# A change to a kernel

A Trainium2 kernel in Tile for eight cores. Each change is traced through the code before it is run; then its result is given, and at the end why.

## The inputs

From the reference program:

~~~python
D_MODEL = 1024
BATCH = 1
SEQ = 2048
DEPTH = 1
D_MIX = D_MODEL
D_HYENA = D_MIX // 2
D_POOL = D_MIX - D_HYENA
HYENA_ORDER = 2
SHORT_CONV = 3
FILTER_EMB = 33
FILTER_HIDDEN = 64
FILTER_INNER = 2
DECAY_TARGET = 1e-2
FAST_DECAY_PCT = 0.3
SLOW_DECAY_PCT = 1.5
POOL_WINDOWS = (2, 4, 8, 16)
N_POOL_GROUPS = len(POOL_WINDOWS)
POOL_GROUP = D_POOL // N_POOL_GROUPS
D_HY_STREAMS = (HYENA_ORDER + 1) * D_HYENA
D_IN_PROJ = D_HY_STREAMS + D_HYENA + 2 * D_POOL
DEEPNORM_ALPHA = (2.0 * DEPTH) ** 0.25
DEEPNORM_BETA = (8.0 * DEPTH) ** -0.25
LN_EPS = 1e-5
kernel_name = "hybrid_hyena_pool_adaln_deepnorm_encoder"
_drawn_inputs = setup_float32
def setup_float32(seed: int = 0) -> dict:
    key = jax.random.key(0)
    ks = jax.random.split(key, 21)
    f32 = jnp.float32
    def nrm(k, shape, scale):
        return jax.random.normal(k, shape, f32) * scale
    n = DEPTH
    return {
        "x": nrm(ks[0], (BATCH, SEQ, D_MODEL), 1.0),
        "c": nrm(ks[1], (BATCH, D_MODEL), 1.0),
        "w_ada": nrm(ks[2], (n, D_MODEL, 3 * D_MODEL), 0.5 * D_MODEL ** -0.5),
        "b_ada": nrm(ks[3], (n, 3 * D_MODEL), 0.02),
        "w_in": nrm(ks[4], (n, D_MODEL, D_IN_PROJ), D_MODEL ** -0.5),
        "b_in": nrm(ks[5], (n, D_IN_PROJ), 0.02),
        "conv_w": nrm(ks[6], (n, SHORT_CONV, D_HY_STREAMS), SHORT_CONV ** -0.5),
        "conv_b": nrm(ks[7], (n, D_HY_STREAMS), 0.02),
        "filt_w1": nrm(ks[8], (n, FILTER_EMB, FILTER_HIDDEN), FILTER_EMB ** -0.5),
        "filt_b1": nrm(ks[9], (n, FILTER_HIDDEN), 0.1),
        "filt_w_inner": nrm(ks[10], (n, FILTER_INNER, FILTER_HIDDEN, FILTER_HIDDEN), FILTER_HIDDEN ** -0.5),
        "filt_b_inner": nrm(ks[11], (n, FILTER_INNER, FILTER_HIDDEN), 0.1),
        "filt_w_out": nrm(ks[12], (n, FILTER_HIDDEN, HYENA_ORDER * 2 * D_HYENA),
                          FILTER_HIDDEN ** -0.5 * (SEQ / 8.0) ** -0.5),
        "filt_freq": 1.0 + nrm(ks[13], (n, FILTER_HIDDEN), 0.1),
        "hyena_bias": nrm(ks[14], (n, HYENA_ORDER, D_HYENA), 1.0),
        "pool_w": nrm(ks[15], (n, N_POOL_GROUPS, POOL_GROUP, POOL_GROUP), POOL_GROUP ** -0.5),
        "pool_scale": 1.0 + nrm(ks[16], (n, D_POOL), 0.1),
        "w_out": nrm(ks[17], (n, D_MIX, D_MODEL), D_MIX ** -0.5 * DEEPNORM_BETA),
        "b_out": nrm(ks[18], (n, D_MODEL), 0.02),
        "ln_g": 1.0 + nrm(ks[19], (n, D_MODEL), 0.05),
        "ln_b": nrm(ks[20], (n, D_MODEL), 0.02),
    }
def setup_float32(seed=0):
    import zlib
    import numpy as np
    out = dict(_drawn_inputs(seed))
    spreads = {}
    factors = {'b_in': 3.832, 'pool_scale': 8.0, 'b_out': 8.0, 'ln_b': 2.95}
    for name, (base, spread) in spreads.items():
        noise = np.random.default_rng([zlib.crc32(name.encode()), seed]).standard_normal(out[name].shape)
        drawn = base * np.exp(spread * noise) if base else spread * noise
        out[name] = jnp.asarray(drawn.astype(out[name].dtype))
    for name, factor in factors.items():
        out[name] = (out[name] * factor).astype(out[name].dtype)
    return out
def setup_inputs():
    return {k: jnp.asarray(v).astype(jnp.bfloat16) for k, v in setup_float32(0).items()}
~~~

## The kernel

This version passes the check below. Parts that the changes do not touch are left out, as marked.

~~~python
import math
from contextlib import ExitStack
import ml_dtypes
import numpy as np
import concourse.bass as bass
import concourse.tile as tile
from concourse import mybir
from concourse.libnrt import PhysicalAddress, get_dma_mask_from_physical, logical_to_physical_core_id
BF = mybir.dt.bfloat16
F32 = mybir.dt.float32
ACT = mybir.ActivationFunctionType
ALU = mybir.AluOpType
GROUPS = [list(range(8))]
L = 2048
N = 4096
MAGIC = 12582912.0
TWO_PI_DOWN = 6.283185
ALPHA = 2.0 ** 0.25
WINDOWS = (2, 4, 8, 16)
def input_shard_spec():
    cores = ("core_a", "core_b", "hbm")
    return {
        "w_ada": (None, None, cores),
        "b_ada": (None, cores),
        "hyena_bias": (None, None, cores),
        "pool_scale": (None, cores),
        "pool_w": (None, ("core_a", "core_b"), None, "hbm"),
    }
def _bf(a):
    return np.ascontiguousarray(np.asarray(a, dtype=np.float64).astype(np.float32).astype(ml_dtypes.bfloat16))
# ... lines 31 to 81 left out
    ct, st = c_.transpose(2, 0, 1), s_.transpose(2, 0, 1)
# ... lines 83 to 92 left out
        def block(ti, to, width):
            src = np.arange(128 * ti, 128 * ti + 128)[:, None]
            dst = to + np.arange(width)[None, :]
            m = ((src >= lo_[dst]) & (src < hi_[dst])) / (hi_[dst] - lo_[dst]).astype(np.float64)
            return m - (src == dst)
# ... lines 98 to 102 left out
_C = _constants()
def kernel(tc, ins, outs):
# ... lines 105 to 110 left out
    ET = mybir.EngineType
    with ExitStack() as es:
        pool = es.enter_context(tc.sbuf_pool(name="sb", bufs=1))
        pool2 = es.enter_context(tc.sbuf_pool(name="sb2", bufs=2))
        psA = es.enter_context(tc.psum_pool(name="psA", bufs=5))
        psB = es.enter_context(tc.psum_pool(name="psB", bufs=3))
        es.enter_context(tc.manual_schedule(engines={ET.SP, ET.Pool, ET.Activation, ET.PE, ET.DVE}))
        def ps(p=psA, dtype=F32):
            if dtype == BF:
                return p.tile([128, 1024], BF, tag="ps", name="psb")
            return p.tile([128, 512], F32, tag="ps", name="psf")
        def sb(shape, name, dtype=BF, tag=None):
            return pool.tile(shape, dtype, name=name, tag=tag or name)
        PADL = 2
        mats = sb([128, 1024], "mats")
        ID = mats[:, 0:128]
        FA = mats[:, 128:256]
        FU = mats[:, 256:512]
        AI = mats[:, 512:768]
# ... lines 130 to 151 left out
        def xtile(n):
            return xst[:, n, :]
        def load_x(n):
            for h in range(2):
                nc.sync.dma_start(out=xtile(n)[:, 512 * h:512 * h + 512], in_=x[0, 128 * n:128 * n + 128, 512 * h:512 * h + 512])
# ... lines 157 to 207 left out
        drA = nc.dram_tensor("drA", [2, 32, 4096], BF)
        zz = sb([128, 2, 1024], "zz", tag="zz")
        U = pool.tile([128, 8, 1024], BF, tag="bigA", name="U")
        Ug = pool.tile([128, 2, 8, 512], BF, tag="bigB", name="Ug")
        junk = sb([1, 2], "junk")
        uown = sb([128, 2, 8, 64], "uown", tag="yp")
        def xt_mm(n):
            px = ps(psA, BF)
            for k in range(8):
                nc.tensor.transpose(px[:, 128 * k:128 * k + 128], xtile(n)[:, 128 * k:128 * k + 128], ID)
            return px
        def xt_ev(n, px, act=False):
            d = U[:, :, 128 * n:128 * n + 128]
            s_ = px[:].rearrange("p (k t) -> p k t", k=8)
            if act:
                nc.scalar.copy(d, s_)
            else:
                nc.vector.tensor_copy(d, s_)
        def xt(n, act=False):
            xt_ev(n, xt_mm(n), act)
# ... lines 228 to 240 left out
        nc.vector.tensor_add(msend[:], pm[:, 0:3], bada[:])
        pf = ps(psB)
        for h in range(2):
            nc.tensor.matmul(pf[64 * h:64 * h + 64, 0:4], lhsT=frows[:], rhs=ID[0:4, 0:4], start=True, stop=True)
        fs = sb([128, 1], "fs", F32)
        nc.vector.tensor_scalar(out=fs[:], in0=pf[:, 0:1], scalar1=1.0 / (2 * math.pi), scalar2=None, op0=ALU.mult)
        fb = sb([128, 3], "fb", F32)
        nc.vector.tensor_scalar(out=fb[:], in0=pf[:, 1:4], scalar1=fs[:], scalar2=None, op0=ALU.mult)
        hsend = sb([64, 256], "hsend")
        modT = sb([128, 8, 3], "modT", F32)
# ... lines 251 to 258 left out
        def prep_scale(m, ks):
            for k in ks:
                nc.vector.tensor_scalar(out=wsm[:, k, 128 * m:128 * m + 128], in0=wsb[:, k, 128 * m:128 * m + 128],
                                        scalar1=sc1[:, k:k + 1], scalar2=None, op0=ALU.mult)
        def prep_bias(m):
            lo = 64 if m == 2 else 0
            pb = ps(psB)
            for k in range(8):
                nc.tensor.matmul(pb[lo:128, 0:1], lhsT=wsb[:, k, 128 * m + lo:128 * m + 128], rhs=shb[:, k:k + 1], start=(k == 0), stop=(k == 7))
            nc.vector.tensor_add(pbias[m][lo:128, :], pb[lo:128, 0:1], vecs[m][lo:128, 0:1])
            if m < 2:
                nc.vector.scalar_tensor_tensor(out=q1b[m][:], in0=pbias[m][:], scalar=vecs[m][:, 2:3], in1=vecs[m][:, 4:5], op0=ALU.mult, op1=ALU.add)
        def project(m, i, pj, ks):
            for k in ks:
                nc.tensor.matmul(pj[:], lhsT=wsm[:, k, 128 * m:128 * m + 128], rhs=U[:, k, 512 * i:512 * i + 512] if i < 2 else Ug[:, i - 2, :, 64 * k:64 * k + 64], start=(k == 0), stop=(k == 7))
        CUTS = (0, 510, 1022, 1534, 2048)
        def conv_ops(m, np_, p, q1, dst, i):
            v = vecs[m]
            lo, hi = CUTS[i], CUTS[i + 1]
            n = hi - lo
            sl = slice(512 * i, 512 * i + 512)
            ops = []
            if m:
                ops.append(lambda: nc.vector.tensor_scalar(out=q1[0:np_, sl], in0=p[0:np_, PADL + 512 * i:PADL + 512 * i + 512], scalar1=v[0:np_, 2:3],
                                                           scalar2=v[0:np_, 4:5], op0=ALU.mult, op1=ALU.add))
            t_ = {}
            def first():
                t_[0], t_[1] = (pool2.tile([128, 514], BF, name="cq%d" % q) for q in range(2))
                nc.vector.tensor_scalar(out=t_[0][0:np_, 0:n], in0=p[0:np_, PADL + lo - 1:PADL + hi - 1], scalar1=v[0:np_, 1:2], scalar2=None, op0=ALU.mult)
            ops.append(first)
            ops.append(lambda: nc.vector.tensor_scalar(out=t_[1][0:np_, 0:n], in0=p[0:np_, PADL + lo + 1:PADL + hi + 1], scalar1=v[0:np_, 3:4], scalar2=None, op0=ALU.mult))
            ops.append(lambda: nc.vector.tensor_add(t_[0][0:np_, 0:n], q1[0:np_, lo:hi], t_[0][0:np_, 0:n]))
            ops.append(lambda: nc.vector.tensor_add(dst[0:np_, lo:hi], t_[0][0:np_, 0:n], t_[1][0:np_, 0:n]))
            return ops
        def proj_vx(i):
            pj = ps(psB)
            project(0, i, pj, range(8))
            nc.scalar.activation(out=pA[:, PADL + 512 * i:PADL + 512 * i + 512], in_=pj[:], func=ACT.Identity, bias=pbias[0][:])
            if i < 3:
                nc.scalar.activation(out=q1A[:, 512 * i:512 * i + 512], in_=pj[:], func=ACT.Identity, scale=vecs[0][:, 2:3], bias=q1b[0][:])
            else:
                nc.vector.tensor_scalar(out=q1A[:, 512 * i:512 * i + 512], in0=pA[:, PADL + 512 * i:PADL + 512 * i + 512], scalar1=vecs[0][:, 2:3],
                                        scalar2=vecs[0][:, 4:5], op0=ALU.mult, op1=ALU.add)
        def conv_vx(i):
            for f in conv_ops(0, 128, pA, q1A, sA, i):
                f()
            if i:
                eng = nc.sync if i == 3 else nc.gpsimd
                lo, hi = (0, 960) if i == 1 else ((960, 1472) if i == 2 else (1472, 2048))
                for h in range(2):
                    eng.dma_start(
                        out=drA[h, lo // 64:hi // 64, :].rearrange("a (c b) -> c a b", b=64),
                        in_=sA[64 * h:64 * h + 64, lo:hi].rearrange("p (a b) -> p a b", b=64))
        kk = sb([128, 64, 64], "kk", tag="kkkim")
        wfog = wfo[:].rearrange("p o (g c) -> p c o g", c=2)
        def taps_mm(bb):
            pk = ps(psA)
            for b8 in range(8):
                b = 8 * bb + b8
                for c2 in range(2):
                    nc.tensor.matmul(pk[64 * c2:64 * c2 + 64, 64 * b8:64 * b8 + 64], lhsT=hE[:, b, :],
                                     rhs=wfog[:, c2, :, :], start=True, stop=True)
            return pk
        def taps_mul(bb, pk):
            nc.vector.tensor_mul(
                kk[:, :, 8 * bb:8 * bb + 8].rearrange("p (o g) b -> p b o g", o=2),
                pk[:].rearrange("p (b o g) -> p b o g", b=8, o=2),
                dec[:, 8 * bb:8 * bb + 8, :].unsqueeze(2).to_broadcast([128, 8, 2, 32]))
            if bb == 0:
                for c2 in range(2):
                    p0 = 64 * c2
                    nc.vector.tensor_add(
                        kk[p0:p0 + 1, :, 0], kk[p0:p0 + 1, :, 0],
                        hbias[p0:p0 + 1, :, :].rearrange("p o (g c) -> p c (o g)", c=2)[:, c2, :])
        gbc = sb([128, 1024], "gbc")
        def gate_rows(h):
            pgb = ps(psB)
            for i in range(4):
                k = 4 * h + i
                nc.tensor.matmul(pgb[:, 128 * i:128 * i + 128], lhsT=gateb[:, k:k + 1].to_broadcast([128, 128]), rhs=ID, start=True, stop=True)
            nc.scalar.copy(gbc[:, 512 * h:512 * h + 512], pgb[:])
        hprev = [None]
        def mlp_mm(layer):
            pp = ps(psB)
            if layer == 0:
                for h in range(2):
                    nc.tensor.matmul(pp[64 * h:64 * h + 64, 0:128], lhsT=w1[:], rhs=zt[:, 128 * h:128 * h + 128], start=True, stop=True)
            else:
                nc.tensor.matmul(pp[:, 0:128], lhsT=wi[:, layer - 1, :], rhs=hprev[0][:], start=True, stop=True)
            y = pool2.tile([128, 128], F32, name="mlpy")
            nc.scalar.activation(out=y[:], in_=pp[:, 0:128], func=ACT.Identity, scale=fs[:], bias=fb[:, layer:layer + 1])
            return y
        def mlp_sin(layer, y):
            r = pool2.tile([128, 128], F32, name="mlpr")
            nc.vector.tensor_scalar(out=r[:], in0=y[:], scalar1=MAGIC, scalar2=MAGIC, op0=ALU.add, op1=ALU.subtract)
            nc.vector.tensor_sub(r[:], y[:], r[:])
            if layer < 2:
                hprev[0] = pool2.tile([128, 128], BF, name="mlph")
                nc.scalar.activation(out=hprev[0][:], in_=r[:], func=ACT.Sin, scale=TWO_PI_DOWN)
            else:
                for h in range(2):
                    nc.scalar.activation(out=hsend[:].rearrange("p (b a) -> p b a", a=4)[:, :, 2 * h:2 * h + 2],
                                         in_=r[64 * h:64 * h + 64, :].rearrange("p (b a) -> p b a", a=2), func=ACT.Sin, scale=TWO_PI_DOWN)
        y_ = mlp_mm(0)
        px = ps(psA, BF)
        for k in range(8):
            nc.tensor.transpose(px[:, 128 * k:128 * k + 128], xown[:, 128 * k:128 * k + 128], ID)
# ... lines 366 to 372 left out
        x1 = xt_mm(1)
        hv = hrecv[:].rearrange("p r (b i) -> p r b i", i=4)
        bfm = sb([128, 32, 128], "bfm")
        bim = sb([128, 32, 128], "bim")
        xres = sb([128, 2, 1024], "xres")
        lng = sb([128, 1024], "lng")
        lnb = sb([128, 1024], "lnb")
        bob = sb([128, 1024], "bob")
        with tc.collective(replica_groups=GROUPS, shared_outs=[modT[:]], sems=1) as cc:
            cc.remote_dma_broadcast_einops(modT[:], msend[:], remote_sem=cc.sems[0], repeat="R p f -> S p R f")
            cc.wait_inc(cc.sems[0], 16, acquire=[modT[:]])
        nc.vector.tensor_scalar(out=sc1[:], in0=mod[:, 8:16], scalar1=1.0, scalar2=None, op0=ALU.add)
        nc.vector.tensor_copy(shb[:], mod[:, 0:8])
        nc.vector.tensor_copy(gateb[:], mod[:, 16:24])
# ... lines 387 to 409 left out
        xt(3, True)
        pv = ps(psB, BF)
        for m in range(3):
            nc.tensor.transpose(pv[:, 8 * m:8 * m + 6], vrows[:, 2 * m:2 * m + 2, :].rearrange("r s q -> r (s q)"), ID[0:6, 0:6])
        for m in range(3):
            nc.vector.tensor_copy(vecs[m][:], pv[:, 8 * m:8 * m + 6])
        prep_bias(0)
        xt(4)
        xt(5, True)
        proj_vx(0)
        nc.vector.tensor_copy(hE[0:64, :, 0:32].rearrange("p b (r i) -> p r b i", i=4), hv)
        nc.vector.tensor_copy(hE[64:128, ::-1, ::-1][:, :, 0:32].rearrange("p b (r i) -> p r b i", i=4), hv)
        xt(6)
        xt(7)
        pks = [taps_mm(bb) for bb in range(3)]
        proj_vx(1)
        for bb in range(3):
            taps_mul(bb, pks[bb])
        pks += [taps_mm(bb) for bb in (3, 4)]
        gate_rows(0)
        gate_rows(1)
        conv_vx(0)
        conv_vx(1)
        wo = sb([128, 8, 1024], "wo")
        proj_vx(2)
        taps_mul(3, pks[3])
        taps_mul(4, pks[4])
        pks += [taps_mm(bb) for bb in (5, 6, 7)]
        for k in range(8):
            nc.scalar.activation(out=wsm[:, k, 128:256], in_=wsb[:, k, 128:256], func=ACT.Identity, scale=sc1[:, k:k + 1])
        conv_vx(2)
        taps_mul(5, pks[5])
        taps_mul(6, pks[6])
        proj_vx(3)
        prep_bias(1)
        conv_vx(3)
        taps_mul(7, pks[7])
        for h in range(2):
            nc.sync.dma_start(out=zz[:, h, :], in_=drA[h, :, :].rearrange("a (c f) -> (a c) f", c=4))
        nc.sync.dma_start(out=bim[:, 16:32, :], in_=biv[:, 16:32, :])
        nc.sync.dma_start(out=wo[:, 4:8, :], in_=ins["w_out"][0, 512:1024, :].rearrange("(k p) n -> p k n", p=128))
        nc.sync.dma_start(out=wpin[:], in_=wv[:, :, 4, bass.ds((pid // 2) * 128, 128)])
        nc.sync.dma_start(out=pw[:], in_=ins["pool_w"].rearrange("o g c d -> (o g c) d"))
        nc.sync.dma_start(out=wsb[:, :, 320:384], in_=wv[:, :, 5, bass.ds(pid * 64, 64)])
        nc.sync.dma_start(out=wo[:, 0:4, :], in_=ins["w_out"][0, 0:512, :].rearrange("(k p) n -> p k n", p=128))
        nc.sync.dma_start(out=band[:], in_=cst["band"][bass.ds(pid // 2, 1), :, :].rearrange("o p f -> (o p) f"))
        nc.sync.dma_start(out=bob[:], in_=ins["b_out"].to_broadcast([128, 1024]))
        nc.sync.dma_start(out=xres[:], in_=x[0].rearrange("(j s p) d -> s p j d", j=2, s=8)[bass.ds(pid, 1), :, :, :].rearrange("s p j d -> (s p) j d"))
        for t_, nm in ((lng, "ln_g"), (lnb, "ln_b")):
            nc.sync.dma_start(out=t_[:], in_=ins[nm].to_broadcast([128, 1024]))
        gaf = sb([128, 32, 128], "gaf", tag="gafxr")
        kre = sb([128, 2, 32, 64], "kre", tag="hEkre")
        kim = sb([128, 2, 32, 64], "kim", tag="kkkim2")
        late = []
        latex = []
        pend = [0]
        seq = [0, 0]
        def post(n):
            while n > 0 and late:
                late.pop(0)()
                seq[1] += 1
                n -= 1
        def need(tok):
            while seq[1] < tok:
                post(1)
        def postx(n):
            while n > 0 and latex:
                tok, f = latex.pop(0)
                need(tok)
                f()
                n -= 1
        def psw(dtype=F32):
            while pend[0] >= 2:
                post(1)
            pend[0] += 1
            return ps(psB, dtype)
        def add(f):
            late.append(f)
            seq[0] += 1
            return seq[0]
        def evac(*fns):
            for f in fns[:-1]:
                add(f)
            def last():
                fns[-1]()
                pend[0] -= 1
            return add(last)
        tok = {}
        def cp(eng, d, s_):
            if eng == 0:
                return lambda: nc.vector.tensor_copy(d, s_)
            return lambda: nc.scalar.copy(d, s_)
        def spectrum_a(o):
            for q in range(4 * o, 4 * o + 4):
                pg = psw()
                for i in range(8):
                    og = 8 * q + i
                    for ri in range(2):
                        nc.tensor.matmul(pg[64 * ri:64 * ri + 64, 64 * i:64 * i + 64], lhsT=kk[:, og, :],
                                         rhs=FA[:, 64 * ri:64 * ri + 64], start=True, stop=True)
                tok["gaf%d" % o] = evac(cp(q % 2, gaf[:, :, 16 * q:16 * q + 16].rearrange("p k c -> p c k"), pg[:].rearrange("p (c k) -> p c k", k=32)))
                yield 0.45
        def spectrum_b(o):
            need(tok["gaf%d" % o])
            for q in range(4):
                pr = psw()
                for i in range(8):
                    k1 = 8 * q + i
                    nc.tensor.matmul(pr[:, 64 * i:64 * i + 64], lhsT=bfm[:, k1, :], rhs=gaf[:, k1, 64 * o:64 * o + 64], start=True, stop=True)
                kq = slice(8 * q, 8 * q + 8)
                prv = pr[:].rearrange("p (k c) -> p k c", c=64)
                evac(cp(q % 2, kre[0:64, o, kq, :], prv[0:64]), cp(q % 2, kim[64:128, o, kq, :], prv[64:128]))
                if q % 2:
                    k2q = slice(8 * q - 8, 8 * q + 8)
                    add(lambda k2q=k2q: nc.vector.tensor_copy(kre[64:128, o, k2q, :], kre[0:64, o, k2q, :]))
                    tok["spec%d" % o] = add(lambda k2q=k2q: nc.vector.tensor_scalar(out=kim[0:64, o, k2q, :], in0=kim[64:128, o, k2q, :], scalar1=-1.0, scalar2=None, op0=ALU.mult))
                yield 0.45
        def drain(g):
            for _ in g:
                post(1)
        sg = sb([64, 2048], "sg", tag="qA")
        G2T = sb([128, 16, 64], "G2T")
        wpT = sb([128, 8, 128], "wpT")
        pg2 = sb([128, 2052], "pg2", tag="pA")
        pgT = sb([128, 16, 128], "pgT", tag="sA")
        yp = sb([128, 16, 64], "yp", tag="yp")
        xr = sb([128, 2, 1024], "xr", F32, tag="gafxr")
        gob = sb([128, 1024], "gob", F32)
        def work_x2():
            for i in range(4):
                pj = psw()
                project(1, i, pj, range(4))
                yield 1.05
                project(1, i, pj, range(4, 8))
                sl = slice(512 * i, 512 * i + 512)
                t_ = evac(lambda sl=sl, i=i, pj=pj: nc.scalar.activation(out=pB[:, PADL + 512 * i:PADL + 512 * i + 512], in_=pj[0:64, :], func=ACT.Identity, bias=pbias[1][0:64, :]),
                     lambda sl=sl, i=i, pj=pj: nc.scalar.activation(out=sg[:, sl], in_=pj[64:128, :], func=ACT.Silu, bias=pbias[1][64:128, :]))
                lo, hi = CUTS[i], CUTS[i + 1]
                for f_ in conv_ops(1, 64, pB, q1B, sB, i) + [lambda lo=lo, hi=hi: nc.gpsimd.tensor_mul(sB[:, lo:hi], sB[:, lo:hi], sg[:, lo:hi])]:
                    latex.append((t_, f_))
                yield 1.05
        def scale_wo(ks):
            for k in ks:
                nc.gpsimd.tensor_mul(wo[:, k, :], wo[:, k, :], gbc[:])
        def work_g2():
            postx(len(latex))
            pgt = psw(BF)
            for i in range(16):
                nc.tensor.transpose(pgt[:, 64 * i:64 * i + 64], sB[:, 128 * i:128 * i + 128], ID[0:64, 0:64])
            tok["g2"] = evac(cp(1, G2T[:].rearrange("p i c -> p (i c)"), pgt[:]))
            yield 1.0
        def work_pool_w1():
            ppt = psw(BF)
            for k in range(8):
                nc.tensor.transpose(ppt[:, 128 * k:128 * k + 128], wpin[:, k, :], ID)
            tok["wpT"] = evac(cp(1, wpT[:].rearrange("p k d -> p (k d)"), ppt[:]))
            yield 0.6
        def work_pool_w2():
            need(tok["wpT"])
            prep_bias(2)
            pwe = psw()
            for k in range(8):
                nc.tensor.matmul(pwe[:, 64 * k:64 * k + 64], lhsT=wpT[:, k, :], rhs=pw[:], start=True, stop=True)
            s8 = sc1[:].unsqueeze(2).to_broadcast([128, 8, 64])
            evac(lambda: nc.vector.tensor_mul(wsm[:, :, 256:320], pwe[:].rearrange("p (k c) -> p k c", c=64), s8))
            tok["pw"] = add(lambda: nc.vector.tensor_mul(wsm[:, :, 320:384], wsb[:, :, 320:384], s8))
            yield 1.0
        def work_pool():
            need(tok["pw"])
            for i in range(4):
                pj = psw()
                project(2, i, pj, range(4))
                yield 1.05
                project(2, i, pj, range(4, 8))
                sl = slice(512 * i, 512 * i + 512)
                tok["pg2"] = evac(lambda sl=sl, pj=pj: nc.scalar.activation(out=pg2[0:64, sl], in_=pj[0:64, :], func=ACT.Identity, scale=vecs[2][0:64, 5:6]),
                     lambda sl=sl, pj=pj: nc.scalar.activation(out=pg2[64:128, sl], in_=pj[64:128, :], func=ACT.Silu, bias=pbias[2][64:128, :]))
                yield 1.05
        def work_pool_t():
            need(tok["pg2"])
            for h in range(2):
                ptt = psw(BF)
                for i in range(8):
                    nc.tensor.transpose(ptt[:, 128 * i:128 * i + 128], pg2[:, 128 * (8 * h + i):128 * (8 * h + i) + 128], ID)
                tok["pgT"] = evac(cp(0, pgT[:, 8 * h:8 * h + 8, :].rearrange("p i c -> p (i c)"), ptt[:]))
                yield 0.6
        def work_band():
            need(tok["pgT"])
            for h in range(2):
                pq = psw()
                a0, a1 = 8 * h, 8 * h + 8
                m0, m1 = max(a0, 1), min(a1, 15)
                B_ = [band[:, 128 * b:128 * b + 128] for b in range(5)]
                def mm(lo, hi, b, off, start, stop):
                    nc.tensor.matmul(pq[:, 64 * (lo - a0):64 * (hi - a0)], lhsT=B_[b], rhs=pgT[:, lo + off:hi + off, 0:64],
                                     start=start, stop=stop, skip_group_check=True)
                if h:
                    mm(a0, a1, 3, -1, True, False)
                    mm(15, 16, 2, 0, False, False)
                    mm(a0, m1, 4, 1, False, False)
                else:
                    mm(a0, a1, 4, 1, True, False)
                    mm(0, 1, 0, 0, False, False)
                    mm(m0, a1, 3, -1, False, False)
                mm(m0, m1, 1, 0, False, True)
                tok["yp"] = evac(lambda h=h, pq=pq: nc.vector.tensor_mul(yp[:, 8 * h:8 * h + 8, :], pq[:].rearrange("p (i c) -> p i c", c=64), pgT[:, 8 * h:8 * h + 8, 64:128]))
                yield 0.9
        def exchange(src, name):
            recv = sb([128, 2, 8, 64], name, tag="z1" if name == "yhr" else name)
            with tc.collective(replica_groups=GROUPS, shared_outs=[recv[:]], sems=1) as cc:
                cc.remote_dma_broadcast_einops(recv[:], src[:].rearrange("p (j s) c -> p j s c", j=2), remote_sem=cc.sems[0],
                                               rearrange="R p j S c -> S p j R c")
                cc.wait_inc(cc.sems[0], 16, acquire=[recv[:]])
            return recv
        def to_lhs(recv, name, p):
            yT = sb([128, 2, 4, 128], name)
            pt_ = ps(p, BF)
            for j in range(2):
                for k in range(4):
                    nc.tensor.transpose(pt_[:, 512 * j + 128 * k:512 * j + 128 * k + 128], recv[:, j, 2 * k:2 * k + 2, :].rearrange("p r c -> p (r c)"), ID)
                if j:
                    nc.vector.tensor_copy(yT[:, j, :, :], pt_[:, 512 * j:512 * j + 512])
                else:
                    nc.scalar.copy(yT[:, j, :, :], pt_[:, 512 * j:512 * j + 512])
            return yT
        def work_yp():
            need(tok["yp"])
            tok["ypr"] = exchange(yp, "ypr")
            scale_wo((1, 0))
            return
            yield
        work = []
        def fill(us):
            while us > 0 and work:
                try:
                    us -= next(work[0])
                except StopIteration:
                    work.pop(0)
        def call(f, *a):
            f(*a)
            return
            yield
        def long_conv(o, zin):
            ga = pool.tile([128, 32, 64], BF, name="ga", tag="zga")
            def stage_a(q):
                pa = ps()
                for i in range(4):
                    g = 4 * q + i
                    for ri in range(2):
                        nc.tensor.matmul(pa[64 * ri:64 * ri + 64, 128 * i:128 * i + 128], lhsT=zin[:, 64 * g:64 * g + 64],
                                         rhs=FU[:, 128 * ri:128 * ri + 128], start=True, stop=True)
                return pa
            def evac_a(q, pa):
                d = ga[:].rearrange("p k (c g) -> p g c k", c=4)[:, 4 * q:4 * q + 4, :, :]
                s_ = pa[:].rearrange("p (g c k) -> p g c k", c=4, k=32)
                if q % 2:
                    nc.vector.tensor_copy(d, s_)
                else:
                    nc.scalar.copy(d, s_)
# ... lines 669 to 671 left out
            postx(2)
            fill(1.1)
            Q = pool.tile([128, 64, 32], BF, name="Q")
            def stage_u(q):
                pu = ps()
                for i in range(8):
                    k1 = 8 * q + i
                    nc.tensor.matmul(pu[:, 64 * i:64 * i + 64], lhsT=bfm[:, k1, :], rhs=ga[:, k1, :], start=True, stop=True)
                us = pool2.tile([128, 512], BF, name="us")
                nc.scalar.copy(us[0:64, :], pu[64:128, :])
                nc.scalar.copy(us[64:128, :], pu[0:64, :])
                return pu, us
            def mult(q, u):
                p12 = pool2.tile([128, 1024], BF, name="p12", tag="mlph")
                nc.vector.tensor_mul(p12[:, 0:512], u[0][:], kre[:, o, 8 * q:8 * q + 8, :].rearrange("p k c -> p (k c)"))
                nc.vector.tensor_mul(p12[:, 512:1024], u[1][:], kim[:, o, 8 * q:8 * q + 8, :].rearrange("p k c -> p (k c)"))
                return p12
            def stage_q(q, p12):
                pq = ps()
                for i in range(8):
                    k1 = 8 * q + i
                    sl = slice(64 * i, 64 * i + 64)
                    nc.tensor.matmul(pq[:, sl], lhsT=bim[:, k1, :], rhs=p12[:, sl], start=True, stop=False)
                    nc.tensor.matmul(pq[:, sl], lhsT=bim[:, k1, :], rhs=p12[:, 512 + 64 * i:512 + 64 * i + 64], start=False, stop=True)
                return pq
            def evac_q(q, pq):
                d = Q[:, :, 8 * q:8 * q + 8].rearrange("p (g c) k -> p k c g", c=4)
                s_ = pq[:].rearrange("p (k c g) -> p k c g", c=4, g=16)
                if q % 2:
                    nc.vector.tensor_copy(d, s_)
                else:
                    nc.scalar.copy(d, s_)
            need(tok["spec%d" % o])
            u0 = stage_u(0)
            m0 = mult(0, u0)
            u1 = stage_u(1)
            post(2)
            fill(1.2)
            m1 = mult(1, u1)
            postx(2)
            pq0 = stage_q(0, m0)
            u2 = stage_u(2)
            evac_q(0, pq0)
            post(2)
            fill(1.0)
            m2 = mult(2, u2)
            postx(2)
            pq1 = stage_q(1, m1)
            u3 = stage_u(3)
            evac_q(1, pq1)
            post(2)
            fill(1.0)
            m3 = mult(3, u3)
            postx(2)
            pq2 = stage_q(2, m2)
            evac_q(2, pq2)
            post(2)
            fill(1.0)
            pq3 = stage_q(3, m3)
            evac_q(3, pq3)
            postx(3)
            fill(1.0)
            post(2)
            Qf = Q[:].rearrange("p c k -> p (c k)")
            R = pool.tile([128, 16, 2, 64], BF, name="R", tag="dR")
            for h in range(2):
                pr_ = ps(psA, BF)
                for i in range(8):
                    g = 8 * h + i
                    nc.tensor.transpose(pr_[:, 128 * i:128 * i + 128], Qf[:, 128 * g:128 * g + 128], ID)
                d = R[:, 8 * h:8 * h + 8, :, :].rearrange("p g r b -> p (g r b)")
                if h:
                    nc.scalar.copy(d, pr_[:])
                else:
                    nc.vector.tensor_copy(d, pr_[:])
            post(2)
            postx(2)
            fill(1.3)
            return R
        work += [work_x2(), work_pool_w1(), spectrum_a(1), work_pool_w2(), spectrum_b(1), work_pool(), work_pool_t(), work_band(), work_yp(), work_g2()]
        fill(3.0)
        post(2)
        drain(spectrum_a(0))
        fill(1.0)
        drain(spectrum_b(0))
        need(tok["spec0"])
        scale_wo((7, 6, 5, 4))
        nc.gpsimd.tensor_mul(gob[:], gbc[:], bob[:])
        scale_wo((3, 2))
        R = long_conv(0, zz[:, 0, :])
        z1 = sb([128, 1024], "z1")
        for h in range(2):
            py = ps()
            for ri in range(2):
                nc.tensor.matmul(py[:], lhsT=AI[:, 128 * ri:128 * ri + 128], rhs=R[:, 8 * h:8 * h + 8, ri, :],
                                 start=(ri == 0), stop=(ri == 1))
            nc.vector.tensor_mul(z1[:, 512 * h:512 * h + 512], py[:], zz[:, 1, 512 * h:512 * h + 512])
        post(2)
        postx(2)
        fill(1.2)
        print("LEFT1", len(work), len(late), len(latex))
        R = long_conv(1, z1)
        print("LEFT2", len(work), len(late), len(latex))
        fill(100.0)
        post(len(late))
        postx(len(latex))
        nc.scalar.activation(out=warm[:], in_=eps[:], func=ACT.Sqrt)
        y2 = sb([128, 16, 64], "y2", tag="wpT")
        for h in range(2):
            py = ps()
            for i in range(8):
                g = 8 * h + i
                for ri in range(2):
                    for par in range(2):
                        nc.tensor.matmul(py[64 * par:64 * par + 64, 64 * i:64 * i + 64], lhsT=R[:, g, ri, :],
                                         rhs=AI2[:, 128 * ri + 64 * par:128 * ri + 64 * par + 64],
                                         start=(ri == 0), stop=(ri == 1), skip_group_check=True)
            dv = y2[:].rearrange("p a (c g) -> p a g c", c=4)[:, :, 8 * h:8 * h + 8, :]
            gv = G2T[:].rearrange("p a (c g) -> p a g c", c=4)[:, :, 8 * h:8 * h + 8, :]
            nc.vector.tensor_mul(dv, py[:].rearrange("p (g c a) -> p a g c", g=8, c=4), gv)
        po = [[ps(psA if j else psB) for n in range(2)] for j in range(2)]
        def out_proj(j, n, yT, k0, first):
            for k in range(4):
                nc.tensor.matmul(po[j][n][:], lhsT=yT[:, j, k, :], rhs=wo[:, k0 + k, 512 * n:512 * n + 512],
                                 start=(first and k == 0), stop=(not first and k == 3), skip_group_check=True)
        yhr = exchange(y2, "yhr")
        ypT = to_lhs(tok["ypr"], "ypT", psA)
        for j in range(2):
            for n in range(2):
                out_proj(j, n, ypT, 4, True)
        for j in range(2):
            nc.vector.scalar_tensor_tensor(out=xr[:, j, :], in0=xres[:, j, :], scalar=ALPHA, in1=gob[:], op0=ALU.mult, op1=ALU.add)
        yhT = to_lhs(yhr, "yhT", psA)
        res = sb([128, 2, 1024], "res", tag="zz")
        CHUNKS = ((0, 0, 256), (0, 256, 512), (0, 512, 1024), (1, 0, 512), (1, 512, 1024))
        allr = [pool.tile([128, 8, 1024], BF, tag="big" + t_, name="allr" + t_) for t_ in "AB"]
        for j in range(2):
            for n in range(2):
                out_proj(j, n, yhT, 0, False)
        for j in range(2):
            s1 = sb([128, 2], f"s1{j}", F32)
            s2 = sb([128, 2], f"s2{j}", F32)
            for n in range(2):
                hv = xr[:, j, 512 * n:512 * n + 512]
                nc.vector.scalar_tensor_tensor(out=hv, in0=po[j][n][:], scalar=1.0, in1=hv, op0=ALU.mult, op1=ALU.add, accum_out=s1[:, n:n + 1])
                sq = pool2.tile([128, 512], BF, name="sq", tag="us")
                nc.scalar.activation(out=sq[:], in_=hv, func=ACT.Square, scale=1.0 / 32, accum_out=s2[:, n:n + 1])
            mu = sb([128, 1], f"mu{j}", F32)
            nc.vector.tensor_scalar(out=mu[:], in0=s1[:, 0:1], scalar1=s1[:, 1:2], scalar2=1.0 / 1024, op0=ALU.add, op1=ALU.mult)
            mu2 = sb([128, 1], f"mu2{j}", F32)
            nc.vector.tensor_mul(mu2[:], mu[:], mu[:])
            var = sb([128, 1], f"var{j}", F32)
            nc.vector.tensor_scalar(out=var[:], in0=s2[:, 0:1], scalar1=s2[:, 1:2], scalar2=mu2[:], op0=ALU.add, op1=ALU.subtract)
            rs = sb([128, 1], f"rs{j}", F32)
            nc.scalar.activation(out=rs[:], in_=var[:], func=ACT.Sqrt, bias=eps[:])
            nc.vector.reciprocal(rs[:], rs[:])
            nm = sb([128, 1], f"nm{j}", F32)
            nc.vector.scalar_tensor_tensor(out=nm[:], in0=mu[:], scalar=-1.0, in1=rs[:], op0=ALU.mult, op1=ALU.mult)
            for jj, c0, c1 in CHUNKS:
                if jj != j:
                    continue
                sl = slice(c0, c1)
                nrm = pool2.tile([128, 512], BF, name="nrm")
                nv = nrm[:, 0:c1 - c0]
                nc.scalar.activation(out=nv, in_=xr[:, j, sl], func=ACT.Identity, scale=rs[:], bias=nm[:])
                nc.vector.tensor_mul(nv, nv, lng[:, sl])
                nc.vector.tensor_add(res[:, j, sl], nv, lnb[:, sl])
        with tc.collective(replica_groups=GROUPS, shared_outs=[allr[0][:], allr[1][:]], sems=len(CHUNKS)) as cc:
            for arm in tc.SwitchCoreId([ET.Pool], n=256):
                base = arm.logical - arm.logical % 8
                dst = logical_to_physical_core_id(base, arm.node_id_4, trn_type="TRN2")
                pa = PhysicalAddress.from_phys(dst, node_id=arm.node_id_4)
                mask = get_dma_mask_from_physical(arm.pa.phys, dst)
                rk = arm.logical % 8
                for ci, (j, c0, c1) in enumerate(CHUNKS):
                    cc.remote_dma(allr[j][:, rk, c0:c1], res[:, j, c0:c1], remote_sem=cc.sems[ci], pid=pa.pnc, routing_id=pa.rid, dma_engine_mask=mask)
                if rk == 0:
                    n_inc = sum(bin(get_dma_mask_from_physical(
                        logical_to_physical_core_id(base + r, arm.node_id_4, trn_type="TRN2"), dst)).count("1") for r in range(8))
                    for ci, (j, c0, c1) in enumerate(CHUNKS):
                        cc.wait_inc(cc.sems[ci], n_inc, acquire=[allr[j][:, :, c0:c1]])
        ov = out[0].rearrange("(j r p) d -> j p r d", j=2, r=8)
        with tc.If(pid == 0):
            for j, c0, c1 in CHUNKS:
                nc.sync.dma_start(out=ov[j, :, :, c0:c1], in_=allr[j][:, :, c0:c1])
~~~

## The check

Each version is built for the chip and then run in the instruction-level simulator with its race detector on. The run must end, and the outputs must be finite and agree with the reference within bounds. A version can fail by a data race, a semaphore race, a deadlock, NaN or inf, wrong values, a read of memory that it has not written, or a refusal by the build. The simulator fills memory that was never written with NaN and refuses most reads of bytes that still belong to an earlier tile. Tile gives a tile its slot at its first write; tiles of one tag take their slots in the order in which the code first writes them, while other ready work may be reordered; a deadlock over slots is found when the kernel is built.

## Change 1, to the kernel above

~~~diff
--- before.py
+++ after.py
@@ -332,7 +332,7 @@
                         hbias[p0:p0 + 1, :, :].rearrange("p o (g c) -> p c (o g)", c=2)[:, c2, :])
         gbc = sb([128, 1024], "gbc")
         def gate_rows(h):
-            pgb = ps(psB)
+            pgb = ps(psA)
             for i in range(4):
                 k = 4 * h + i
                 nc.tensor.matmul(pgb[:, 128 * i:128 * i + 128], lhsT=gateb[:, k:k + 1].to_broadcast([128, 128]), rhs=ID, start=True, stop=True)
@@ -426,8 +426,6 @@
         for bb in range(3):
             taps_mul(bb, pks[bb])
         pks += [taps_mm(bb) for bb in (3, 4)]
-        gate_rows(0)
-        gate_rows(1)
         conv_vx(0)
         conv_vx(1)
         wo = sb([128, 8, 1024], "wo")
@@ -442,6 +440,8 @@
         taps_mul(6, pks[6])
         proj_vx(3)
         prep_bias(1)
+        gate_rows(0)
+        gate_rows(1)
         conv_vx(3)
         taps_mul(7, pks[7])
         for h in range(2):
@@ -522,7 +522,7 @@
                 if q % 2:
                     k2q = slice(8 * q - 8, 8 * q + 8)
                     add(lambda k2q=k2q: nc.vector.tensor_copy(kre[64:128, o, k2q, :], kre[0:64, o, k2q, :]))
-                    tok["spec%d" % o] = add(lambda k2q=k2q: nc.vector.tensor_scalar(out=kim[0:64, o, k2q, :], in0=kim[64:128, o, k2q, :], scalar1=-1.0, scalar2=None, op0=ALU.mult))
+                    tok["spec%d%d" % (o, q)] = add(lambda k2q=k2q: nc.vector.tensor_scalar(out=kim[0:64, o, k2q, :], in0=kim[64:128, o, k2q, :], scalar1=-1.0, scalar2=None, op0=ALU.mult))
                 yield 0.45
         def drain(g):
             for _ in g:
@@ -639,16 +639,14 @@
             return
             yield
         work = []
+        credit = [0.0]
         def fill(us):
-            while us > 0 and work:
-                try:
-                    us -= next(work[0])
-                except StopIteration:
-                    work.pop(0)
-        def call(f, *a):
-            f(*a)
-            return
-            yield
+            credit[0] += us
+            while credit[0] > 0.2 and work:
+                credit[0] -= next(work.pop(0), 0.0)
+        def weave(*items):
+            for g_, n in items:
+                work.extend([g_] * n)
         def long_conv(o, zin):
             ga = pool.tile([128, 32, 64], BF, name="ga", tag="zga")
             def stage_a(q):
@@ -701,36 +699,38 @@
                     nc.vector.tensor_copy(d, s_)
                 else:
                     nc.scalar.copy(d, s_)
-            need(tok["spec%d" % o])
+            while "spec%d3" % o not in tok:
+                fill(0.3)
+            need(tok["spec%d3" % o])
             u0 = stage_u(0)
             m0 = mult(0, u0)
             u1 = stage_u(1)
             post(2)
-            fill(1.2)
+            fill(1.4)
             m1 = mult(1, u1)
             postx(2)
             pq0 = stage_q(0, m0)
             u2 = stage_u(2)
             evac_q(0, pq0)
             post(2)
-            fill(1.0)
+            fill(1.3)
             m2 = mult(2, u2)
             postx(2)
             pq1 = stage_q(1, m1)
             u3 = stage_u(3)
             evac_q(1, pq1)
             post(2)
-            fill(1.0)
+            fill(1.3)
             m3 = mult(3, u3)
             postx(2)
             pq2 = stage_q(2, m2)
             evac_q(2, pq2)
             post(2)
-            fill(1.0)
+            fill(1.3)
             pq3 = stage_q(3, m3)
             evac_q(3, pq3)
             postx(3)
-            fill(1.0)
+            fill(1.3)
             post(2)
             Qf = Q[:].rearrange("p c k -> p (c k)")
             R = pool.tile([128, 16, 2, 64], BF, name="R", tag="dR")
@@ -748,13 +748,16 @@
             postx(2)
             fill(1.3)
             return R
-        work += [work_x2(), work_pool_w1(), spectrum_a(1), work_pool_w2(), spectrum_b(1), work_pool(), work_pool_t(), work_band(), work_yp(), work_g2()]
+        gx, sa, sb_, gp = work_x2(), spectrum_a(1), spectrum_b(1), work_pool()
+        weave((gx, 4), (sa, 1), (gx, 1), (sa, 1), (gx, 1), (work_pool_w1(), 2), (sa, 1), (gx, 1), (sa, 1), (gx, 1),
+              (work_pool_w2(), 2), (gp, 1), (sb_, 1), (gp, 1), (sb_, 1), (gp, 1), (sb_, 1), (gp, 1), (sb_, 1), (gp, 4),
+              (gp, 1), (gx, 1), (sa, 1), (sb_, 1), (work_pool_t(), 3), (work_band(), 3), (work_yp(), 1), (work_g2(), 2))
         fill(3.0)
         post(2)
         drain(spectrum_a(0))
         fill(1.0)
         drain(spectrum_b(0))
-        need(tok["spec0"])
+        need(tok["spec03"])
         scale_wo((7, 6, 5, 4))
         nc.gpsimd.tensor_mul(gob[:], gbc[:], bob[:])
         scale_wo((3, 2))
@@ -769,10 +772,10 @@
         post(2)
         postx(2)
         fill(1.2)
-        print("LEFT1", len(work), len(late), len(latex))
+        print("LEFT1", len(work), len(late), len(latex), credit)
         R = long_conv(1, z1)
-        print("LEFT2", len(work), len(late), len(latex))
-        fill(100.0)
+        print("LEFT2", len(work), len(late), len(latex), credit)
+        fill(200.0)
         post(len(late))
         postx(len(latex))
         nc.scalar.activation(out=warm[:], in_=eps[:], func=ACT.Sqrt)
@@ -808,34 +811,51 @@
         for j in range(2):
             for n in range(2):
                 out_proj(j, n, yhT, 0, False)
-        for j in range(2):
-            s1 = sb([128, 2], f"s1{j}", F32)
-            s2 = sb([128, 2], f"s2{j}", F32)
-            for n in range(2):
-                hv = xr[:, j, 512 * n:512 * n + 512]
-                nc.vector.scalar_tensor_tensor(out=hv, in0=po[j][n][:], scalar=1.0, in1=hv, op0=ALU.mult, op1=ALU.add, accum_out=s1[:, n:n + 1])
-                sq = pool2.tile([128, 512], BF, name="sq", tag="us")
-                nc.scalar.activation(out=sq[:], in_=hv, func=ACT.Square, scale=1.0 / 32, accum_out=s2[:, n:n + 1])
-            mu = sb([128, 1], f"mu{j}", F32)
+        st = [[sb([128, n_], f"st{j}{i}", F32) for i, n_ in enumerate((2, 2, 1, 1, 1, 1, 1))] for j in range(2)]
+        def ln_add(j, n):
+            hv = xr[:, j, 512 * n:512 * n + 512]
+            nc.vector.scalar_tensor_tensor(out=hv, in0=po[j][n][:], scalar=1.0, in1=hv, op0=ALU.mult, op1=ALU.add, accum_out=st[j][0][:, n:n + 1])
+        def ln_sq(j, n):
+            sq = pool2.tile([128, 512], BF, name="sq", tag="us")
+            nc.scalar.activation(out=sq[:], in_=xr[:, j, 512 * n:512 * n + 512], func=ACT.Square, scale=1.0 / 32, accum_out=st[j][1][:, n:n + 1])
+        def ln_mu(j):
+            s1, s2, mu, mu2, var, rs, nm = st[j]
             nc.vector.tensor_scalar(out=mu[:], in0=s1[:, 0:1], scalar1=s1[:, 1:2], scalar2=1.0 / 1024, op0=ALU.add, op1=ALU.mult)
-            mu2 = sb([128, 1], f"mu2{j}", F32)
             nc.vector.tensor_mul(mu2[:], mu[:], mu[:])
-            var = sb([128, 1], f"var{j}", F32)
+        def ln_var(j):
+            s1, s2, mu, mu2, var, rs, nm = st[j]
             nc.vector.tensor_scalar(out=var[:], in0=s2[:, 0:1], scalar1=s2[:, 1:2], scalar2=mu2[:], op0=ALU.add, op1=ALU.subtract)
-            rs = sb([128, 1], f"rs{j}", F32)
             nc.scalar.activation(out=rs[:], in_=var[:], func=ACT.Sqrt, bias=eps[:])
             nc.vector.reciprocal(rs[:], rs[:])
-            nm = sb([128, 1], f"nm{j}", F32)
             nc.vector.scalar_tensor_tensor(out=nm[:], in0=mu[:], scalar=-1.0, in1=rs[:], op0=ALU.mult, op1=ALU.mult)
-            for jj, c0, c1 in CHUNKS:
-                if jj != j:
-                    continue
-                sl = slice(c0, c1)
-                nrm = pool2.tile([128, 512], BF, name="nrm")
-                nv = nrm[:, 0:c1 - c0]
-                nc.scalar.activation(out=nv, in_=xr[:, j, sl], func=ACT.Identity, scale=rs[:], bias=nm[:])
-                nc.vector.tensor_mul(nv, nv, lng[:, sl])
-                nc.vector.tensor_add(res[:, j, sl], nv, lnb[:, sl])
+        def ln_act(j, c0, c1):
+            nrm = pool2.tile([128, 512], BF, name="nrm")
+            nc.scalar.activation(out=nrm[:, 0:c1 - c0], in_=xr[:, j, c0:c1], func=ACT.Identity, scale=st[j][5][:], bias=st[j][6][:])
+            return nrm
+        def ln_out(j, c0, c1, nrm):
+            nv = nrm[:, 0:c1 - c0]
+            nc.vector.tensor_mul(nv, nv, lng[:, c0:c1])
+            nc.vector.tensor_add(res[:, j, c0:c1], nv, lnb[:, c0:c1])
+        ln_add(0, 0)
+        ln_sq(0, 0)
+        ln_add(0, 1)
+        ln_sq(0, 1)
+        ln_mu(0)
+        ln_add(1, 0)
+        ln_var(0)
+        n0 = ln_act(0, 0, 256)
+        n1 = ln_act(0, 256, 512)
+        ln_add(1, 1)
+        ln_out(0, 0, 256, n0)
+        ln_out(0, 256, 512, n1)
+        n2 = ln_act(0, 512, 1024)
+        ln_sq(1, 0)
+        ln_sq(1, 1)
+        ln_mu(1)
+        ln_out(0, 512, 1024, n2)
+        ln_var(1)
+        for c0 in (0, 512):
+            ln_out(1, c0, c0 + 512, ln_act(1, c0, c0 + 512))
         with tc.collective(replica_groups=GROUPS, shared_outs=[allr[0][:], allr[1][:]], sems=len(CHUNKS)) as cc:
             for arm in tc.SwitchCoreId([ET.Pool], n=256):
                 base = arm.logical - arm.logical % 8
~~~

### Trace

1. Hunks in order.
 - `gate_rows` takes `ps(psA)` instead of `psB`, and both calls move behind `prep_bias(1)`.
 - `tok["spec%d"]` becomes `tok["spec%d%d" % (o, q)]`.
 - `fill` becomes a credit counter that pops one list entry per `next`; `call` goes and `weave` comes.
 - `long_conv` gets a `while` on `spec%d3` and larger fills.
 - The work list becomes an interleave of generators.
 - `need(tok["spec03"])` replaces the old key, the prints change, and `fill(200.0)` ends the list.
 - The layer norm becomes `ln_*` helpers with `st` tiles, reordered over DVE and ACT.

2. `gate_rows` and slots: psA has five. At the new place `taps_mm` 5, 6 and 7 have been emitted, and `taps_mul(5)` and `taps_mul(6)` come before. Only `pks[7]` and the two `pgb` tiles can still be waiting, so three banks of five. Each `pgb` is emptied by `nc.scalar.copy(gbc[...])`, with no dependence on the later `taps_mul(7)`. The four 128-column matmuls each use `start=True`; the Trainium skill's PSUM page says this clears bits and not data, and nothing accumulates there, so the earlier column blocks survive.

3. Who reads `gbc`? `scale_wo` and the `gob` multiply on Pool, all after `drain(spectrum_b(0))`, plus `work_yp`. `gateb` is written right after the first collective. Writer still precedes readers in the code, and Tile sees both tiles.

4. Spec keys: the `add` sits under `if q % 2`, so q=1 makes `spec01` and q=3 makes `spec03`; for o=1, `spec11` and `spec13`. Readers ask for `spec03` and `"spec%d3" % o`. Those keys exist once q=3 has run, and waiting for the q=3 token covers all earlier `late` entries, since `late` is first in, first out. No printed line reads the old key.

5. Entries against yields.
 - `work_x2`: eight yields; entries 4+1+1+1+1, then one closing entry.
 - `spectrum_a(1)`: four yields; entries 1+1+1+1, one closing.
 - `spectrum_b(1)`: four and one closing.
 - `work_pool`: eight; 1+1+1+1+4, one closing.
 - `work_pool_w1`, `work_pool_w2`: one yield, two entries each. `work_pool_t`, `work_band`: two yields, three entries. `work_g2`: one, two entries.
 - `work_yp`: its `return` stands before the `yield`, so one `next` runs the whole body, and the default 0.0 absorbs the stop.
 No generator is cut short, and none calls `fill` on itself.

6. Token order along the list: `wpT` is set by `work_pool_w1`, ahead of `work_pool_w2`; `pw` by `work_pool_w2`, ahead of `gp`; `gaf1` reaches its last value at the fourth `sa`, ahead of the first `sb_`; `pg2`, `pgT` and `yp` follow in sequence. `work_g2` runs `postx(len(latex))` after all eight `gx` steps. No `KeyError` and no early token.

7. Can `psw` spin for ever? `while pend[0] >= 2: post(1)` spins if both pending tiles are half-projected, because such a tile has no `late` entry. `gx` is half open after its 1st, 3rd, 5th and 7th entries; `gp` likewise. All eight `gx` entries precede `gp`, so at most one tile is half open. Middle trip: `gx` entry 5 opens tile T (pend at most 2), `sa` entry 2 posts until pend is 1 and takes T+1, and `gx` entry 6 queues T's evacuation. `work_pool_w1` then posts `sa`'s copy first and T's later. The loop ends.

8. PSUM slots while a tile is half open: `fill(3.0)` runs credit 3.0, 1.95, 0.9, -0.15, so three `gx` steps and i=1 half open when `drain(spectrum_a(0))` asks for four tiles. The old loop also stopped after three steps (1.95, 0.9, -0.15), and the same four requests followed. At each request at most two tiles are live, so of three slots one has its evacuation already emitted. With `gp` entry 1 open, `sb_` takes a second slot; before `sb_` entry 2 the posts empty the first `sb_` tile. `prep_bias(2)` calls `ps(psB)` without counting, but pend is at most 2 there, none is half open, and its `tensor_add` follows at once. Three slots suffice, without a circle over engines.

9. Accumulation split by other matmuls: `project(..., range(4))` starts, another generator's matmuls go to their own tile, then `range(4, 8)` continues with `start=False`. The PSUM page limits a start's clearing to its own 2 KiB bank, and every `ps` tile is a full bank of 2048 bytes. The partial sum is kept.

10. Loop in `long_conv`: each `fill(0.3)` adds credit, so a negative balance recovers and entries get popped until `sb_` has run q=3. For o=0 the key is present beforehand. Spectrum 1 writes `gaf` columns 64 to 127 and `kre[:, 1]`, `kim[:, 1]`, which convolution 0 does not read. Lines 669 to 671 are left out; whether they name `call` cannot be seen, and no printed line does.

11. End of the list: all remaining yields sum to far less than 200, so `fill(200.0)` empties `work`; `post(len(late))` and `postx(len(latex))` follow. Hence `G2T`, `tok["ypr"]` and the last readers of `U`, `Ug` and `wpT` are emitted before `y2` and `allr` reuse the tags. `xr` on `gafxr` comes after every `gaf` read.

12. Layer norm data: the tuple `(2, 2, 1, 1, 1, 1, 1)` unpacks as s1, s2, mu, mu2, var, rs, nm; `st[j][5]` is rs and `st[j][6]` is nm. Names `st00` to `st16` are distinct, with sizes equal to the removed tiles. Both `ln_add`s of a half precede `ln_mu`, both `ln_sq`s precede `ln_var`. The arithmetic and the operands are those removed. The five `ln_out` ranges equal `CHUNKS`, so `res` is fully written.

13. Could the two `nrm` slots lock DVE against ACT? ACT order: squares of half 0, square root, n0, n1, n2, squares of half 1, square root, two more. DVE order: adds and statistics of half 0 with add (1,0) between, add (1,1), out n0, out n1, mu of half 1, out n2, var of half 1, outs. n2 needs n0 released: out n0 waits only for ACT n0, already ahead. The next half-1 tile needs n1, then n2 released; both outs precede var of half 1 on DVE, or wait on nothing later than n2. `sq` is only written by ACT, so its two slots recycle. No cycle.

14. Weighing: the riskiest new accesses are the half-open projections sharing psB with interleaved generators. They close on the ordering of all `gx` entries before `gp` and on `while pend[0] >= 2`. The `nrm` rotation closes on `ln_out(0, 0, 256, n0)` standing before `n2`'s needs. The remaining doubt lies in the unseen lines of `long_conv`. The expectation is that the version passes.

Verdict before the run: it passes the check (chance of passing: 88 in 100).

### Result

The version passed the check.

## Why change 1 passed

A near version read memory that it had not written, or went out of bounds:

~~~text
concourse.bass_interp.WorkerFailure: Worker process crashed during simulation: 1 (exit code 1), 2 (exit code 1), 3 (exit code 1), 4 (exit code 1), 5 (exit code 1), 6 (exit code 1), 7 (exit code 1), 8 (exit code 1)
Worker 1 raised RuntimeError: Attempt to read data for sbuf tensor kre_694 (id: 84) accessed memory that's potentially conflicting with
- hE_127 (line 123, id: 25)
(The other workers' errors are in this exception's `raised`, and on stderr.)
~~~

From that version to this one:

~~~diff
--- before.py
+++ after.py
@@ -523,5 +523,5 @@
                     k2q = slice(8 * q - 8, 8 * q + 8)
                     add(lambda k2q=k2q: nc.vector.tensor_copy(kre[64:128, o, k2q, :], kre[0:64, o, k2q, :]))
-                    tok["spec%d" % o] = add(lambda k2q=k2q: nc.vector.tensor_scalar(out=kim[0:64, o, k2q, :], in0=kim[64:128, o, k2q, :], scalar1=-1.0, scalar2=None, op0=ALU.mult))
+                    tok["spec%d%d" % (o, q)] = add(lambda k2q=k2q: nc.vector.tensor_scalar(out=kim[0:64, o, k2q, :], in0=kim[64:128, o, k2q, :], scalar1=-1.0, scalar2=None, op0=ALU.mult))
                 yield 0.45
         def drain(g):
@@ -700,7 +700,7 @@
                 else:
                     nc.scalar.copy(d, s_)
-            while "spec%d" % o not in tok:
+            while "spec%d3" % o not in tok:
                 fill(0.3)
-            need(tok["spec%d" % o])
+            need(tok["spec%d3" % o])
             u0 = stage_u(0)
             m0 = mult(0, u0)
@@ -758,5 +758,5 @@
         fill(1.0)
         drain(spectrum_b(0))
-        need(tok["spec0"])
+        need(tok["spec03"])
         scale_wo((7, 6, 5, 4))
         nc.gpsimd.tensor_mul(gob[:], gbc[:], bob[:])
~~~

The change pulls `spectrum_b(1)` apart into single list entries, so convolution 1 can arrive before that generator has finished. The delicate place is the guard in `long_conv`. In `spectrum_b` a token is added at q=1 and again at q=3. In the near version both used one key, `"spec%d" % o`, so `while "spec%d" % o not in tok` could stop after q=1, with `kre` and `kim` written only for k1 0 to 15. `mult(2, u2)` reads `kre[:, o, 16:24, :]`, of which the q=2 step writes partitions 0 to 63 and only the copy added at q=3 writes 64 to 127; `mult(3, u3)` needs 24 to 31.

The near run's message fits this: a read of `kre` met bytes still belonging to `hE`, the tile named by the tag `hEkre`. The message names no slice. For o=0 the drained generator leaves the q=3 token under either key, so the lines that differ act on o=1 alone, and there on k1 16 to 31, which the q=1 token does not cover.

Here the loop is `while "spec%d3" % o not in tok: fill(0.3)`, followed by `need(tok["spec%d3" % o])`. The key exists only once q=3 has queued its entries, and `late` is emptied from the front, so all writes of `kre[:, 1]` and `kim[:, 1]` are emitted before `stage_u(0)` and the first `mult`. The deciding rule, that most reads of an earlier tile's bytes are refused, comes from the check's text and the message.

On a chip. No chip run of this version is shown, and a pass in the simulator leaves that open.

The trace in hindsight. Step 4 decided it, with step 10: the q=3 key covers all earlier `late` entries, and the loop pops work until that key exists. Neither step named what the old key would have allowed, a stop after q=1.

Lines 669 to 671 stayed unseen in step 10; the pass settles that doubt and the one over half-open psB tiles.

To carry over. When generators that ran one after another are interleaved step by step, check that each completion token is set only by the last step its reader needs, or that the list places that step ahead of the reader, since otherwise a key set at an intermediate step too can let a wait end early.
